# A change to a kernel

A Trainium2 kernel in raw Bass. Each change is traced through the code before it is run; then its result is given, and at the end why.

## The inputs

From the reference program:

~~~python
D_MODEL = 1024
BATCH = 1
SEQ = 2048
DEPTH = 1
CTX_LEN = 256
GRID_W = 64
D_MIX = D_MODEL
D_MLSTM = D_MIX // 2
D_HYENA = D_MIX - D_MLSTM
MLSTM_HEADS = 4
MLSTM_HEAD_DIM = D_MLSTM // MLSTM_HEADS
MLSTM_CHUNK = 64
N_GATES = 4 * MLSTM_HEADS
SHORT_CONV = 3
HYENA_ORDER = 2
FILTER_BANDS = 8
FILTER_EMB = 1 + 2 * FILTER_BANDS
FILTER_HIDDEN = 64
DECAY_TARGET = 1e-2
FAST_DECAY_PCT = 0.3
SLOW_DECAY_PCT = 1.5
MIN_DECAY = math.log(DECAY_TARGET) / SLOW_DECAY_PCT
MAX_DECAY = math.log(DECAY_TARGET) / FAST_DECAY_PCT
RMS_EPS = 1e-6
SPLIT_SIZES = [2 * D_MLSTM, D_MLSTM, D_MLSTM, D_MLSTM, N_GATES, (HYENA_ORDER + 1) * D_HYENA, D_HYENA]
D_IN = sum(SPLIT_SIZES)
kernel_name = "hybrid_mlstm_hyena_prefix_dit"
~~~

The reference program's inputs, by name, type and shape:

~~~text
x: float32 [1, 2048, 1024]
c: float32 [1, 1024]
ctx: float32 [1, 256, 1024]
c_ctx: float32 [1024]
w_mod: float32 [1, 1024, 3072]
b_mod: float32 [1, 3072]
pre_gain: float32 [1, 1024]
post_gain: float32 [1, 1024]
w_in: float32 [1, 1024, 4624]
b_gates: float32 [1, 16]
conv_qk_w: float32 [1, 3, 1024]
conv_qk_b: float32 [1, 1024]
mh_gain: float32 [1, 512]
hy_conv_w: float32 [1, 3, 1536]
hy_conv_b: float32 [1, 1536]
filt_w1: float32 [1, 17, 64]
filt_b1: float32 [1, 64]
filt_freq: float32 [1, 2, 64]
filt_w2: float32 [1, 64, 64]
filt_b2: float32 [1, 64]
filt_w3: float32 [1, 64, 1024]
filt_bias: float32 [1, 2, 512]
w_out: float32 [1, 1024, 1024]
~~~

## The kernel

This version passes the check below. Parts that the changes do not touch are left out, as marked.

~~~python
from collections import namedtuple
from contextlib import ExitStack
import math
import numpy as np
import concourse.bass as bass
from concourse import mybir
from concourse.alu_op_type import AluOpType as ALU
ACT = mybir.ActivationFunctionType
AX = mybir.AxisListType
F32 = mybir.dt.float32
F32R = mybir.dt.float32r
P = 128
D = 1024
KD = D // P
T_LAT, T_CTX = 2048, 256
T_ALL = T_CTX + T_LAT
NT_CTX, NT_LAT = T_CTX // P, T_LAT // P
NT = NT_CTX + NT_LAT
ROW = 64
HEADS = 4
# ... lines 21 to 38 left out
def sem_maker(nc, ctx):
    return lambda name: ctx.enter_context(nc.semaphore(name))
def mem_makers(nc, ctx):
    sb = lambda name, shape, dt=F32: ctx.enter_context(nc.sbuf_tensor(name, shape, dt))
    ps = lambda name, shape, dt=F32: ctx.enter_context(nc.psum_tensor(name, shape, dt))
    return sb, ps
def spread(src):
    return src.partition_broadcast(P)
# ... lines 47 to 65 left out
ROOT_D = float(math.sqrt(D))
N_MOD = 8
HC = HEADS * NT
QUARTER = 32
# ... lines 70 to 78 left out
X_AT = 32768
HANDED_BYTES = 81920
class Opening:
    def __init__(self, nc, ctx, base):
        sem = sem_maker(nc, ctx)
        at = lambda name, shape, offset, dt=F32: nc.alloc_sbuf_tensor_at(name, shape, dt, offset=base + offset)
        self.layer = at("layer", [P, 2, HALF_T], 0, F32R)
        self.w3 = at("w3", [P, 2 * P], 8192)
        self.w3_hi = at("w3_hi", [P, 2 * P], 9216, F32R)
        self.w3_lo = at("w3_lo", [P, 2 * P], 10240, F32R)
        self.fb = at("fb", [P, 2, P], 11264)
        self.window = at("window", [P, N2, P], 12288)
        self.xin = at("xin", [P, T_LAT], X_AT)
# ... lines 92 to 105 left out
def project(nc, d, s, svec, ident, hidden, opening):
    with ExitStack() as ctx:
        sb, ps = mem_makers(nc, ctx)
        sem = sem_maker(nc, ctx)
# ... lines 110 to 116 left out
        work = sb("work", [P, 3 * D])
# ... lines 118 to 122 left out
        modrow = [work[:, 2 * D + i * TILE:2 * D + (i + 1) * TILE] for i in range(2)]
        svec_wide = hidden[:, 0:KD * QUARTER].rearrange("p (k m) -> p k m", k=KD)
        quarters = hidden[:, KD * QUARTER:KD * QUARTER + 2]
        second = sb("second", [P, D])
# ... lines 127 to 134 left out
        power = sb("power", [P, 2])
# ... lines 136 to 142 left out
        gate_row, post_row = gate_rows[:, 0:D], gate_rows[:, D:2 * D]
# ... lines 144 to 156 left out
        rows = [work[:, 0:D], work[:, D:2 * D]] + \
            [stage[:, 2, :, :].rearrange("p k n -> p (k n)")[:, i * D:(i + 1) * D] for i in range(2)]
# ... lines 159 to 194 left out
        gate_in = sem("gate_in")
# ... lines 196 to 222 left out
        def _(sp):
            def load_x(j):
                src = d["ctx"][j * P:(j + 1) * P, :] if j < NT_CTX else d["x"][(j - NT_CTX) * P:(j - NT_CTX + 1) * P, :]
                sp.dma_start(rows[row_of(j)], src).then_inc(x_loaded[row_of(j)], 16)
# ... lines 227 to 263 left out
            def load_gate(c):
# ... lines 265 to 268 left out
                sp.dma_start(stage_g, d["w_mod"][N_MOD + c]).then_inc(gate_in, 16)
            def row_transfers(n):
# ... lines 271 to 282 left out
                if n == ENDS_OUT:
                    sp.wait_ge(dve_row, 6)
                    for dr in range(2):
                        end = P - 1 if dr == 0 else 0
                        sp.dma_start(s["small"][dr, 0], bsum[:, dr, end:end + 1]).then_inc(ends_out, 16)
                        sp.dma_start(s["small"][dr, 1], mrow[:, dr, end:end + 1]).then_inc(ends_out, 16)
                if n == CHAIN_IN:
                    sp.wait_ge(ends_out, 64)
                    for dr in range(2):
                        sp.dma_start(chain[:, dr, :, :], s["small"][dr, 0:2].rearrange("w (h c) -> h w c", h=HEADS))\
                          .then_inc(ends_in, 16)
                if n == MPREV_OUT:
                    sp.wait_ge(dve_row, 10)
                    for dr in range(2):
                        sp.dma_start(s["small"][dr, 2].rearrange("(h c) -> h c", h=HEADS), mp[:, dr, :])\
                          .then_inc(mprev_out, 16)
                if n == MPREV_IN:
                    sp.wait_ge(mprev_out, 32)
                    for dr in range(2):
                        sp.dma_start(mprev[:, dr:dr + 1], s["small"][dr, 2]).then_inc(mprev_in, 16)
# ... lines 303 to 306 left out
                if n == ROWS_OUT:
                    sp.wait_ge(dve_row, 13)
                    sp.wait_ge(act_row, 6)
                    for dr in range(2):
                        sp.dma_start(s["rows"][dr], mrow[:, dr, :]).then_inc(rows_out, 16)
                        sp.dma_start(s["small"][dr, 3], wcol[:, dr:dr + 1]).then_inc(rows_out, 16)
                if n == GATE_OUT:
                    sp.wait_ge(gate_row_step, 3)
                    sp.dma_start(s["gate"], gate_row).then_inc(gate_out, 16)
# ... lines 316 to 327 left out
            for n, (t0, width) in enumerate([CTX_T] + LAT_T, G0):
# ... lines 329 to 332 left out
            for i, (t, c0, width) in enumerate(pair_steps(NT)):
# ... lines 334 to 360 left out
            for g in range(2):
                load_after(13 + 2 * g, 1)
                for i, (t, c0, width) in enumerate(pair_steps(NT_LAT)):
                    if i == EDGE:
                        load_after(14 + 2 * g, 0)
                    store(bank_free, n + 1, s["ozh"][g, t, :, c0:c0 + width], n % 4, width)
# ... lines 367 to 385 left out
        def _(pe):
            def turn(j):
# ... lines 388 to 391 left out
                for k in range(KD):
                    mm = pe.transpose(turned_bank(j, k), rows[row_of(j)][:, k * P:(k + 1) * P], ident[:, :])
# ... lines 394 to 402 left out
            for c in range(N_MOD):
                pe.wait_ge(mod_loaded[c], 16)
                for k in range(KD):
                    at = k % 4 * QUARTER
                    mm = pe.matmul(bank[c // 2][at:at + QUARTER, c % 2 * SLOT:(c % 2 + 1) * SLOT], svec_wide[:, k, :],
# ... lines 408 to 450 left out
            for n, (t0, width) in enumerate([CTX_T] + LAT_T, G0):
# ... lines 452 to 462 left out
            def turn_rows():
                pe.wait_ge(act_row, 6)
                for dr in range(2):
                    for w, row in enumerate((arow, wsrow, emrow)):
# ... lines 467 to 470 left out
            for i, (t, c0, width) in enumerate(pair_steps(NT)):
                if i == EDGE:
                    weights(4)
                for c in GATE_SUMS.get(n, ()):
# ... lines 475 to 497 left out
            for g in range(2):
                weights(13 + 2 * g)
                for i, (t, c0, width) in enumerate(pair_steps(NT_LAT)):
# ... lines 501 to 515 left out
        def _(act):
            act.wait_ge(first_in, 32)
            act.activation(svec[:, :, :], cvec[:, :, :], ACT.Silu).then_inc(svec_ready, 1)
            def square(j):
                act.wait_ge(x_loaded[row_of(j)], 16 * rows_before(j))
                act.activation(h_lo[:, :, bass.ts(j, P)], rows[row_of(j)].rearrange("p (k t) -> p k t", k=KD),
                               ACT.Square, accum_out=sumsq[:, j:j + 1]).then_inc(ssq_ready, 1)
            def modulate(j):
                stream = int(j < NT_CTX)
# ... lines 525 to 602 left out
            for n, (t0, width) in enumerate([CTX_T] + LAT_T, G0):
# ... lines 604 to 623 left out
            for i, (t, c0, width) in enumerate(pair_steps(NT)):
# ... lines 625 to 654 left out
            for g, func in enumerate((ACT.Sigmoid, ACT.Silu)):
                split(14 + 2 * g, 0, g + 8, n)
                for i, (t, c0, width) in enumerate(pair_steps(NT_LAT)):
# ... lines 658 to 678 left out
        def _(pool):
            def root(j):
                pool.wait_ge(ssq_ready, j + 1)
                pool.tensor_tensor(rstd[:, j:j + 1], sumsq[:, j:j + 1], power[:, 1:2], ALU.add)\
                    .then_inc(eps_added, 1)
                pool.wait_ge(eps_added, j + 1)
                pool.tensor_tensor(rstd[:, j:j + 1], rstd[:, j:j + 1], power[:, 0:1], ALU.pow)\
# ... lines 686 to 691 left out
            pool.memset(power[:, 0:1], -0.5).then_inc(power_set, 1)
            pool.memset(power[:, 1:2], D * EPS).then_inc(power_set, 1)
# ... lines 694 to 706 left out
        def _(dve):
            def normalise(j):
                dve.wait_ge(rstd_ready, j + 1)
                dve.tensor_scalar(rows[row_of(j)], rows[row_of(j)], rstd[:, j:j + 1], None, ALU.mult)\
# ... lines 711 to 746 left out
            def modulate(j):
                stream = int(j < NT_CTX)
# ... lines 749 to 764 left out
            def taps(n, slot, c, r, width, blk, rows):
                dve.wait_ge(raw_ready, c + 1)
                dve.wait_ge(bank_free, n + 1)
                u = raw[r][:, 0:width].rearrange("p (a b) -> p a b", a=rows)
                y = res[slot][:, 0:width].rearrange("p (a b) -> p a b", a=rows)
                e = width // rows
# ... lines 771 to 799 left out
            def accumulate_gate(c):
                dve.wait_ge(gate_in, 16 * (c + 1))
# ... lines 802 to 907 left out
                                                    fcol[:, 2 * layer + 1:2 * layer + 2], ALU.add, ALU.mult)
                        if step == 1:
                            ins = dve.tensor_scalar(k, a, 1.0 / (2 * math.pi), MAGIC, ALU.mult, ALU.add)
                        elif step == 2:
                            ins = dve.tensor_scalar(k, k, -MAGIC, None, ALU.add)
                        elif step in (3, 4):
                            ins = dve.scalar_tensor_tensor(a, k, -(TWO_PI_A, TWO_PI_B)[step - 3], a, ALU.mult, ALU.add)
                        elif step == 5:
                            ins = dve.tensor_scalar(a, a, PI_DOWN, -PI_DOWN, ALU.min, ALU.max)
                        ins.then_inc(hid_step[j], 1)
            for i, done in enumerate((O0, O0 + NT_LAT, O0 + A_TILES, O0 + A_TILES + NT_LAT, Z0)):
                split(14 + i, i % 2, done)
                if i % 4 == 0:
                    reduced(i // 4)
            dve.wait_ge(opening.layer_hi, 2)
            layer, w3_hi = opening.layer, opening.w3_hi
            for e in range(2):
                high, low = (slice(h * HALF_P, (h + 1) * HALF_P) for h in (e, 1 - e))
                dve.tensor_tensor(layer[low, e, :], hidden[high, :], layer[high, e, :].bitcast(F32), ALU.subtract)\
                   .then_inc(opening.layer_lo, 1)
            dve.wait_ge(opening.w3_high, 1)
            dve.tensor_tensor(opening.w3_lo[:, :], opening.w3[:, :], w3_hi[:, :].bitcast(F32), ALU.subtract)\
               .then_inc(opening.w3_low, 1)
# ... lines 931 to 937 stand in the diff
        at = lambda name, shape, offset: nc.alloc_sbuf_tensor_at(name, shape, F32, offset=base + offset)
        self.kq = at("kq", [P, SLOTS, HEADS, P], 0)
        self.v1 = at("v1", [P, SLOTS, HEADS, V1], 8192)
        self.cols = at("cols", [P, 2, 3, HC], 16448)
        self.mpb = at("mpb", [P, 2, HC], 18176)
        self.wc = at("wc", [P, 2, HC], 18752)
        self.mask = at("mask", [P, 2, P], 19328)
# ... lines 945 to 953 stand in the diff
    def load_kv(self, sp, s, c):
        slot = c % SLOTS
        sp.dma_start(self.kq[:, slot], s["k"][c]).then_inc(self.kv_in[slot], 16)
        sp.dma_start(self.v1[:, slot, :, 0:DH], s["v"][c].rearrange("p (h v) -> p h v", h=HEADS))\
          .then_inc(self.kv_in[slot], 16)
    def load(self, sp, d, s):
        self.load_kv(sp, s, 0)
        sp.dma_start(self.cols[:, :, :, :].rearrange("p d w r -> p (d w r)"), s["cols"]).then_inc(self.cols_in, 16)
        for dr in range(2):
            sp.dma_start(self.wc[:, dr, :], spread(s["small"][dr, 3])).then_inc(self.wc_in, 16)
        self.load_kv(sp, s, 1)
        sp.dma_start(self.gain[:, :], d["gaincol"]).then_inc(self.wo_in, 16)
        for half in range(2):
            cut = slice(half * HEADS, (half + 1) * HEADS)
# ... lines 968 to 976 stand in the diff
        sem = sem_maker(nc, ctx)
        y_hi = sb("y_hi", [P, KD, P], F32R)
        sb("early_m", [P, LAYER_BYTES // 4])
        yh = sb("yh", [P, 2, HEADS, P])
# ... lines 981 to 989 stand in the diff
        rinv = sb("rinv", [P, 2, HEADS])
        sumsq = sb("sumsq_o", [P, 2, 2])
# ... lines 992 to 998 stand in the diff
        CB = sb("CB", [P, NT_LAT + 1, HEADS, V1])
        late = nc.alloc_sbuf_tensor_at("late", [P, 6 * D], F32, offset=early.raw_offset)
        y_lo = nc.alloc_sbuf_tensor_at("y_lo", [P, KD, P], F32R, offset=early.raw_offset + 4 * 6 * D)
        wib = nc.alloc_sbuf_tensor_at("wib", [P, 2, HEADS, P], F32, offset=early.raw_offset + 4 * 7 * D)
        x = late[:, 0:2 * D].rearrange("p (b n) -> p b n", b=2)
        E = late[:, 2 * D:3 * D].rearrange("p (d h t) -> p d h t", d=2, h=HEADS)
# ... lines 1005 to 1010 stand in the diff
        h = kw[:, 0, 0]
        yb = kw[:, 0, 1]
        squared_heads = kw[:, 1, 0]
        squared_out = [kw[:, 1, c].rearrange("p h t -> p (h t)") for c in range(2)]
        psS = ps("psS", [P, HEADS, P])
        psY = ps("psY", [P, HEADS, P])
        psK = [psS, psY]
        psN = ps("psN", [P, 4, TILE])[:, :, 0:2 * V1].rearrange("p (d a) (b v) -> p d a b v", d=2, b=2)
# ... lines 1019 to 1025 stand in the diff
        wo_low_h = sem("wo_low_h")
        kv_in = early.kv_in
        k_turned = sem("k_turned")
        kwf_ready = sem("kwf_ready")
        kwb_ready = sem("kwb_ready")
        uf_ready = sem("uf_ready")
        ub_ready = sem("ub_ready")
        cf_ready = sem("cf_ready")
        ub_taken = sem("ub_taken")
        cb_ready = sem("cb_ready")
        step_in = [sem(f"step_in{i}") for i in range(2)]
        fin_in = [sem(f"fin_in{i}") for i in range(2)]
# ... lines 1038 to 1044 stand in the diff
        q_scaled = sem("q_scaled")
        s_ready = sem("s_ready")
        p_ready = sem("p_ready")
        num_ready = sem("num_ready")
        den_step = sem("den_step")
        h_step = sem("h_step")
        h_ready = sem("h_ready")
        gated = sem("gated")
        zz_ready = sem("zz_ready")
        ssq_ready = sem("ssq_ready_m")
        guard_added = sem("guard_added")
        rinv_ready = sem("rinv_ready")
        y_ready = sem("y_ready")
        y_turned = sem("y_turned")
        ym_hi = sem("ym_hi")
        ym_lo = sem("ym_lo")
        yh_hi = sem("yh_hi")
        yh_lo = sem("yh_lo")
        hy_summed = sem("hy_summed")
        acc_ready = sem("acc_ready")
        squared = sem("squared_o")
        z_ready = sem("z_ready")
        root_step = sem("root_step")
        res_ready = sem("res_ready")
        block = ctx.enter_context(nc.Block())
        def column(dr, which, c, hd):
            return cols[:, dr, which, c + hd * NT:c + hd * NT + 1]
        def decay(dr, c, hd):
            return wc[:, dr, c + hd * NT:c + hd * NT + 1]
        def backward_done(c):
            return c + 1 if c < 2 else c
        def lat(n):
            return LAST - n
        def kv_slot(n):
            return (n + 1) % 2
        def steps_in(n):
            return (48 if n % 2 else 16) + 80 * (n // 2)
        def scaled_q(n):
            return z[:, 1].rearrange("p (d h t) -> p d h t", d=2, h=HEADS) if n == 1 else wib
        @block.sync
        def _(sp):
            def load_kv(c):
                sp.wait_ge(uf_ready, c - SLOTS + 1)
                sp.wait_ge(ub_ready, backward_done(c - SLOTS))
                early.load_kv(sp, s, c)
# ... lines 1090 to 1098 stand in the diff
                sp.wait_ge(ub_ready, backward_done(c))
                sp.dma_start(qT[:, kv_slot(n)], s["q"][lat(n)]).then_inc(step_in[n % 2], 16)
# ... lines 1101 to 1115 stand in the diff
                b = n % 2
                if n >= 2:
                    sp.wait_ge(yh_lo, n - 1)
                sp.dma_start(yh[:, b], s["y"][lat(n)]).then_inc(yh_in[b], 16)
            def load_x(n):
                b = n % 2
                if n < 2:
                    sp.wait_ge(wo_low_m, HEADS)
                sp.dma_start(x[:, b], d["x"][bass.ts(lat(n), P), :]).then_inc(x_in[b], 16)
            def store(n):
                b = n % 2
                sp.wait_ge(res_ready, n + 1)
# ... lines 1128 to 1147 stand in the diff
                if 0 < n < LAST:
                    load_step(n + 1)
                    load_fin(n + 1)
                    load_yh(n + 1)
                if n >= 2:
                    store(n - 2)
                if n < NT_LAT:
                    load_x(n)
            for b in range(2):
                sp.wait_ge(out_done[b], 16 * (NT_LAT // 2))
        @block.gpsimd
        def _(pool):
            pool.memset(v1[:, :, :, DH:V1], 1.0).then_inc(const_set, 1)
            pool.memset(power[:, 0, :], -0.5).then_inc(const_set, 1)
            pool.memset(power[:, 1, :], DH * EPS).then_inc(const_set, 1)
# ... lines 1163 to 1169 stand in the diff
                    pool.wait_ge(p_ready, n)
                else:
# ... lines 1172 to 1179 stand in the diff
            def scale_q(n, dr):
                pool.wait_ge(wi_ready, 2 * n + dr + 1)
                if n == 0:
                    pool.wait_ge(step_in[0], steps_in(0))
                w = scaled_q(n)[:, dr]
# ... lines 1185 to 1191 stand in the diff
                pool.tensor_tensor(zg[:, b], og[:, b], zg[:, b], ALU.mult).then_inc(zz_ready, 1)
            def head_root(n):
                b = n % 2
                pool.wait_ge(ssq_ready, n + 1)
                pool.tensor_tensor(rinv[:, b, :], ssq[:, b, :], power[:, 1, :], ALU.add).then_inc(guard_added, 1)
                pool.wait_ge(guard_added, n + 1)
                pool.tensor_tensor(rinv[:, b, :], rinv[:, b, :], power[:, 0, :], ALU.pow).then_inc(rinv_ready, 1)
            def out_root(n):
                b = n % 2
                if n >= 2:
                    pool.wait_ge(res_ready, n - 1)
                pool.wait_ge(squared, 2 * n + 2)
                pool.tensor_tensor(root[:, b:b + 1], sumsq[:, b, 0:1], sumsq[:, b, 1:2], ALU.add).then_inc(root_step, 1)
                pool.wait_ge(root_step, 3 * n + 1)
                pool.tensor_tensor(root[:, b:b + 1], root[:, b:b + 1], power_o[:, 1:2], ALU.add).then_inc(root_step, 1)
# ... lines 1207 to 1213 stand in the diff
                low_wo(k)
            cover(0)
            for dr in range(2):
                scale_q(0, dr)
            cover(1)
            for dr in range(2):
                scale_q(1, dr)
            for n in range(1, NT_LAT + 2):
                if 1 < n < NT_LAT:
                    scale_q(n, 0)
                if 0 < n <= NT_LAT:
                    gates(n - 1)
                if 1 < n < NT_LAT:
                    scale_q(n, 1)
                if 0 < n <= NT_LAT:
                    head_root(n - 1)
                if n + 1 < NT_LAT:
                    cover(n + 1)
                if n >= 2:
                    out_root(n - 2)
        @block.tensor
        def _(pe):
            def turn_k(c):
                pe.wait_ge(kv_in[c % SLOTS], 32 * (c // SLOTS) + 32)
# ... lines 1238 to 1268 left out
            def scores(n):
                slot = kv_slot(n)
                pe.wait_ge(step_in[n % 2], steps_in(n))
# ... lines 1272 to 1316 left out
            def turn_y(n):
                pe.wait_ge(y_ready, n + 1)
# ... lines 1319 to 1337 left out
        def _(act):
            act.wait_ge(early.cols_in, 16)
            def weigh_forward(c):
                act.wait_ge(k_turned, c + 1)
                if c >= 2:
                    act.wait_ge(uf_ready, c - 1)
                for hd in range(HEADS):
                    ins = act.activation(kw[:, c % 2, 0, hd, :], psK[c % 2][:, hd, :], ACT.Copy,
                                         scale=column(0, 1, c, hd))
                ins.then_inc(kwf_ready, 1)
            def take_backward(c):
                slot = {0: NT_LAT - 1, 1: NT_LAT}.get(c, c - 3)
                act.wait_ge(ub_ready, backward_done(c))
                act.copy(CB[:, slot].rearrange("p (a b) v -> p a b v", a=2), psN[:, 1]).then_inc(ub_taken, 1)
            def scale_gain():
                act.wait_ge(early.wo_in, 48)
                act.activation(gains[:, :], gain[:, :], ACT.Copy, scale=float(math.sqrt(DH))).then_inc(gains_ready, 1)
            def high_wo(k):
                act.wait_ge(early.wo_in, 48)
                if k < HEADS:
                    if k == 0:
                        act.wait_ge(early.y_out, 16 * GROUPS)
                    act.wait_ge(gains_ready, 1)
                    act.activation(w_hi[:, k, :], raw[:, k, :], ACT.Copy, scale=gains[:, k:k + 1])\
                       .then_inc(wo_high, 1)
                else:
                    act.copy(w_hi[:, k, :], raw[:, k, :]).then_inc(wo_high, 1)
            def inter(n, dr):
# ... lines 1366 to 1377 stand in the diff
                    ins = act.activation(scaled_q(n)[:, dr, hd, :], mb[:, b, dr, hd, :], ACT.Exp, scale=-1.0, bias=m)
                ins.then_inc(wi_ready, 1)
            def weights(n, dr):
                act.wait_ge(masked, 2 * n + dr + 1)
                for hd in range(HEADS):
                    ins = act.activation(E[:, dr, hd, :], E[:, dr, hd, :], ACT.Exp, scale=-1.0,
                                         bias=column(dr, 0, lat(n) + NT_CTX, hd))
                ins.then_inc(e_ready, 1)
            def squares(n):
                b = n % 2
                act.wait_ge(gated, n + 1)
                for hd in range(HEADS):
                    ins = act.activation(squared_heads[:, hd, :], og[:, b, hd, :], ACT.Square, accum_out=ssq[:, b, hd:hd + 1])
                ins.then_inc(ssq_ready, 1)
            def out_squares(n):
                b = n % 2
                act.wait_ge(acc_ready, n + 1)
                if n >= 2:
                    act.wait_ge(root_step, 3 * n - 3)
                act.wait_ge(ssq_ready, min(n + 2, NT_LAT))
                for c in range(2):
                    act.activation(squared_out[c], acc[:, c, :], ACT.Square, accum_out=sumsq[:, b, c:c + 1]).then_inc(squared, 1)
            def high_hyena(n):
                act.wait_ge(yh_in[n % 2], 16 * (n // 2) + 16)
                if n:
                    act.wait_ge(hy_summed, n)
                act.copy(y_hi[:, HEADS:KD, :], yh[:, n % 2]).then_inc(yh_hi, 1)
            def high_mlstm(n):
                act.wait_ge(y_turned, n + 1)
                if n:
                    act.wait_ge(acc_ready, n)
                act.copy(y_hi[:, 0:HEADS, :], psY[:, :, :]).then_inc(ym_hi, 1)
            for c in range(NT):
                if c < NT - 1:
                    weigh_forward(c)
                if c >= 1 and c - 1 != 2:
                    take_backward(c - 1)
# ... lines 1415 to 1421 stand in the diff
                    inter(0, c - (NT - 2))
            take_backward(NT - 1)
            high_hyena(0)
            for dr in range(2):
                inter(1, dr)
            for n in range(NT_LAT + 2):
                if 1 < n < NT_LAT:
                    for dr in range(2):
                        inter(n, dr)
                if 0 < n <= NT_LAT:
                    squares(n - 1)
                if 1 < n <= NT_LAT:
                    high_hyena(n - 1)
                if n + 1 < NT_LAT:
# ... lines 1436 to 1444 stand in the diff
            dve.wait_ge(early.cols_in, 16)
            def weigh_backward(c):
                if c < NT - 1:
                    dve.wait_ge(kwf_ready, c + 1)
                else:
                    dve.wait_ge(k_turned, c + 1)
                if c >= 2:
                    dve.wait_ge(ub_ready, backward_done(c - 2))
                w = cols[:, 1, 1, :].rearrange("p (h c) -> p h c", h=HEADS)[:, :, c:c + 1]
                dve.tensor_tensor(kw[:, c % 2, 1], psK[c % 2][:, :, :], w.to_broadcast([P, HEADS, P]), ALU.mult)\
                   .then_inc(kwb_ready, 1)
            def forward(c):
                dve.wait_ge(uf_ready, c + 1)
                if c == 0:
                    dve.tensor_copy(CF[:, 1].rearrange("p (a b) v -> p a b v", a=2), psN[:, 0]).then_inc(cf_ready, 1)
                    return
                dve.wait_ge(cf_ready, c)
                old = CF[:, 1] if c == 1 else CF[:, c - 2]
                for hd in range(HEADS):
                    ins = dve.scalar_tensor_tensor(CF[:, c - 1, hd, :], old[:, hd, :], decay(0, c, hd),
# ... lines 1465 to 1481 stand in the diff
                    dve.wait_ge(ub_taken, 2)
                else:
                    dve.wait_ge(ub_taken, NT - 1)
                    dve.wait_ge(cb_ready, done - 1)
                for hd in range(HEADS):
# ... lines 1487 to 1493 stand in the diff
                if n:
                    dve.wait_ge(gated, n)
                floor = cols[:, :, 2, :].rearrange("p d (h c) -> p d h c", h=HEADS)[:, :, :, c]
                floor = floor.rearrange("p d (a b) -> p d a b", a=2)
                size = psN[:, :, :, :, DH]
                dn = den[:, :, :].rearrange("p d (a b) -> p d a b", a=2)
                dve.scalar_tensor_tensor(dn, size, -1.0, floor, ALU.mult, ALU.max).then_inc(den_step, 1)
                dve.wait_ge(den_step, 3 * n + 1)
                dve.tensor_tensor(dn, size, dn, ALU.max).then_inc(den_step, 1)
                dve.wait_ge(den_step, 3 * n + 2)
                dve.reciprocal(den[:, :, :], den[:, :, :]).then_inc(den_step, 1)
                dve.wait_ge(den_step, 3 * n + 3)
                dve.tensor_tensor(h.rearrange("p (a b) v -> p a b v", a=2), psN[:, 0, :, :, 0:DH],
                                  dn[:, 0].unsqueeze(3).to_broadcast([P, 2, 2, DH]), ALU.mult).then_inc(h_step, 1)
                dve.wait_ge(h_step, n + 1)
                for hd in range(HEADS):
                    ins = dve.scalar_tensor_tensor(h[:, hd, :], psN[:, 1, hd // 2, hd % 2, 0:DH],
                                                   den[:, 1, hd:hd + 1], h[:, hd, :], ALU.mult, ALU.add)
                ins.then_inc(h_ready, 1)
            def products(n):
                dve.wait_ge(s_ready, n + 1)
                dve.wait_ge(e_ready, 2 * n + 2)
                if n:
                    dve.wait_ge(num_ready, n)
                for dr in range(2):
                    ins = dve.tensor_tensor(pm[:, dr], psS[:, :, :], E[:, dr], ALU.mult)
                ins.then_inc(p_ready, 1)
            def low_mlstm(n):
                dve.wait_ge(ym_hi, n + 1)
                dve.tensor_tensor(y_lo[:, 0:HEADS, :], psY[:, :, :], y_hi[:, 0:HEADS, :].bitcast(F32), ALU.subtract)\
                   .then_inc(ym_lo, 1)
            def low_hyena(n):
                dve.wait_ge(yh_hi, n + 1)
                if n == 0:
                    dve.wait_ge(wo_low_h, HEADS)
                dve.tensor_tensor(y_lo[:, HEADS:KD, :], yh[:, n % 2], y_hi[:, HEADS:KD, :].bitcast(F32), ALU.subtract)\
                   .then_inc(yh_lo, 1)
            def outputs(n):
                b = n % 2
                dve.wait_ge(rinv_ready, n + 1)
                dve.wait_ge(zz_ready, n + 1)
                if n:
                    dve.wait_ge(y_turned, n)
                dve.tensor_tensor(yb, zg[:, b], rinv[:, b, :].unsqueeze(2).to_broadcast([P, HEADS, DH]), ALU.mult)\
                   .then_inc(y_ready, 1)
            def gate_out(n):
                b = n % 2
# ... lines 1541 to 1547 stand in the diff
                    dve.tensor_tensor(z[:, b, cut], acc[:, c, :], gate[:, cut], ALU.mult).then_inc(z_ready, 1)
            def residual(n):
                b = n % 2
                dve.wait_ge(root_step, 3 * n + 3)
                dve.wait_ge(z_ready, 2 * n + 2)
                dve.wait_ge(x_in[b], 16 * (n // 2) + 16)
                dve.scalar_tensor_tensor(z[:, b], z[:, b], root[:, b:b + 1], x[:, b], ALU.mult, ALU.add)\
                   .then_inc(res_ready, 1)
            for n in range(NT_LAT + 2):
                if 0 < n <= NT_LAT:
                    heads_out(n - 1)
                if n >= 2:
                    low_mlstm(n - 2)
                if n < NT_LAT:
                    products(n)
                if n == 0:
                    low_hyena(0)
                if 1 < n <= NT_LAT:
                    low_hyena(n - 1)
                if n < LAST:
                    backward(lat(n) + NT_CTX, lat(n))
                if 0 < n <= NT_LAT:
                    outputs(n - 1)
                if n >= 2:
# ... lines 1572 to 1577 left out
F_TILES = N2 // 4
ROW_TILES = NQ // 4
W_TILES = N2 // 2
HALF_P = P // 2
# ... lines 1582 to 1607 left out
def back_tiles(o):
    rows, back = [(o, "back_rows", t) for t in range(ROW_TILES)], [(o, "back", t) for t in range(F_TILES)]
    return rows[0:4] + back[0:1] + rows[4:5] + back[1:2] + rows[5:6] + back[2:4]
# ... lines 1611 to 1632 left out
    tiles = in_time_tiles("P") + signal_tiles("P", "turn") + [("P", "norm", 0)] + signal_tiles(0, "x_outer")
    tiles += filter_outer_tiles("P") + [("P", "norm", 1)] + filter_rows_tiles("P") + inner_pairs("P", None)
# ... lines 1635 to 1652 left out
def placed(tiles, start, earlier):
    places, free, counts = {}, dict(earlier), {"act": 0, "dve": 0}
    for i, tile in enumerate(tiles):
        e, bank = taker(tile), bank_at(start + i)
        counts[e] += 1
        places[tile] = Place(i + 1, bank, e, counts[e], free.get(bank))
# ... lines 1659 to 1661 left out
IN_GROUP, LEFT_BY_GROUP = placed(GROUP, 0, LEFT)
IN_TAIL, _ = placed(TAIL, 0, LEFT)
assert LEFT == LEFT_BY_GROUP
def hyena(nc, d, s, ident, hidden, opening, early):
    with ExitStack() as ctx:
        sb, ps = mem_makers(nc, ctx)
        sem = sem_maker(nc, ctx)
# ... lines 1669 to 1679 left out
        assert nc.sbuf_base == early.raw_offset
# ... lines 1681 to 1684 left out
        assert nc.sbuf_base == early.raw_offset + HANDED_BYTES - X_AT
        x2 = sb("x2", [P, T_LAT])
# ... lines 1687 to 1722 left out
        y_out = early.y_out
        block = ctx.enter_context(nc.Block())
        def in_opening(g, tile):
            return tile[0] == "P" or g == 0
# ... lines 1727 to 1736 left out
        def wait_taken(engine, g, tile, groups_ago=0):
            at = IN_GROUP[tile] if groups_ago else place(g, tile)
            e = at.taken_by
            if in_opening(g, tile):
                engine.wait_ge(taken[e], at.count)
            else:
                wait_count(engine, taken[e], g, TAKEN[e], FIRST[e] + at.count - groups_ago * TAKEN[e])
# ... lines 1744 to 1746 left out
        def wait_bank(g, tile):
            at = place(g, tile)
            if at.before:
                e, n = at.before
# ... lines 1751 to 1754 left out
            return at.bank
        @block.sync
        def _(sp):
# ... lines 1758 to 1781 left out
            def body(g, ahead):
# ... lines 1783 to 1796 left out
                else:
                    early.load(sp, d, s)
# ... lines 1799 to 1826 left out
        def _(pe):
# ... lines 1828 to 1860 left out
            def inner_tile(g, u, stage, rows, src, t):
                wait_taken(pe, g, (u, rows, t))
# ... lines 1863 to 1891 left out
            def back_tile(g, o, t):
                wait_taken(pe, g, (o, "back_rows", (6 * t + 5) // 4))
                dst = bank[wait_bank(g, (o, "back", t))]
                for half in range(2):
                    for b in (0, 2, 1):
                        at = 2 * P * half + HALF_P * b
                        mm = pe.matmul(dst[:, at:at + P], Ai[:, 6 * t + 3 * half + b, :], back[:, b, :],
# ... lines 1899 to 1909 left out
                turn_tile(0, "P", xin, t)
# ... lines 1911 to 1922 left out
                outer_tile(0, ("P", "f_outer", t), f[:, 0], t)
# ... lines 1924 to 1927 left out
                inner_tile(0, "P", "f_inner", "f_rows", A2f, t)
# ... lines 1929 to 2080 left out
        def _(dve):
# ... lines 2082 to 2097 left out
            def weigh(g, u, loads):
                wait_count(dve, group_in, g, 32, 32 * loads)
                for t in range(W_TILES):
                    src = by_order[wait_filled(dve, g, (u, "in_time", t))]
                    at = slice(2 * t, 2 * t + 2)
                    dve.tensor_tensor(f[:, :, at, :].rearrange("p o n c -> p n o c"), src,
                                      window[:, at, :].unsqueeze(2).to_broadcast([P, 2, 2, P]),
# ... lines 2105 to 2138 left out
            def products(g, o, t):
# ... lines 2140 to 2142 left out
                src, at = by_four[wait_filled(dve, g, (o, "x_inner", t))], slice(4 * t, 4 * t + 4)
                re, im = slice(0, HALF_P), slice(HALF_P, P)
                dve.tensor_tensor(prod[:, at, :], src, H[:, 0, at, :], ALU.mult)
                dve.tensor_tensor(crossed[im, t % 2], src[re], H[re, 1, at, :], ALU.mult)
                dve.scalar_tensor_tensor(crossed[re, t % 2], src[im], -1.0, H[im, 1, at, :], ALU.mult, ALU.mult)\
# ... lines 2148 to 2197 left out
def build(nc, d, out, stages=("project", "hyena", "output")):
    scratch = {
        "gates": (P, T_ALL), "k": (NT, P, HEADS, P), "q": (NT_LAT, P, HEADS, P), "v": (NT, P, CH),
        "hy": (3 * GROUPS, P, T_LAT),
        "ozh": (2, NT_LAT, P, CH), "zh": (GROUPS, P, T_LAT), "rows": (2, HEADS * NT, P), "small": (2, 4, HEADS * NT),
        "gate": (1, D), "cols": (P, 6 * HC),
# ... lines 2204 to 2206 left out
    with ExitStack() as ctx:
        svec = ctx.enter_context(nc.sbuf_tensor("svec", [P, KD, 2], F32))
        ident = ctx.enter_context(nc.sbuf_tensor("ident", [P, P], F32))
        with nc.sbuf_tensor("hidden", [P, HALF_T], F32) as hidden:
            handed = nc.sbuf_base
            opening, early = Opening(nc, ctx, handed), Early(nc, ctx, handed)
            project(nc, d, s, svec, ident, hidden, opening)
            if "hyena" in stages:
                hyena(nc, d, s, ident, hidden, opening, early)
        if "output" in stages:
            mixer(nc, d, s, out, ident, early)
# ... lines 2218 to 2267 left out
def lay_out(a):
# ... lines 2269 to 2277 left out
    for kind in range(4):
        at = slice(32 * kind, 32 * kind + HEADS)
        w_gate[:, :, at] = g[:, kind * HEADS:(kind + 1) * HEADS].reshape(KD, P, HEADS).transpose(1, 0, 2)
        gbias[at, 0] = a["b_gates"][0, kind * HEADS:(kind + 1) * HEADS]
    wm = a["w_mod"][0].reshape(KD, P, 3 * D // SLOT, SLOT).transpose(2, 1, 0, 3)
# ... lines 2283 to 2290 left out
    before = row[:, None] <= row[None, :]
    far = np.float32(1e30)
    out = {
        "x": a["x"][0], "ctx": a["ctx"][0],
        "cvec": np.stack([columns(a["c"][0]), columns(a["c_ctx"])], 2),
        "w_mod": wm, "bmod": columns(a["b_mod"][0, :2 * D]), "bgate": a["b_mod"][0, 2 * D:][None],
# ... lines 2297 to 2299 left out
        "mask": np.stack([np.where(before, 0, far), np.where(before.T, 0, far)], 1).astype(np.float32),
# ... lines 2301 to 2307 left out
        "w_out": a["w_out"][0].reshape(KD, P, D).transpose(1, 0, 2),
    }
    return {k: np.ascontiguousarray(v) for k, v in out.items()}
def kernel(**inputs):
# ... lines 2312 to 2317 left out
    out = nc.dram_tensor("out", (T_LAT, D), F32, kind="ExternalOutput").ap()
    build(nc, d, out)
    r = run_bass_kernel_spmd(nc, [arrays], core_ids=[0])
    return r.results[0]["out"].reshape(1, T_LAT, D)
~~~

## The check

Each version is built for the chip and then run in the instruction-level simulator with its race detector on. The run must end, and the outputs must be finite and agree with the reference within bounds. A version can fail by a data race, a semaphore race, a deadlock, NaN or inf, wrong values, a read of memory that it has not written, or a refusal by the build. The simulator fills memory that was never written with NaN and refuses most reads of bytes that still belong to an earlier tile. The race detector takes semaphore waits and drains, with what follows from them, as order. Queue order serves between TensorE's matmuls and transposes, except in the row-tile case below; on another engine it does not order a compute instruction's write after an earlier compute instruction's read, whatever the distance. It also counts as data races, when nothing orders them, two engines on one PSUM bank and 32-partition quadrant, reads included; two matmuls from different row tiles of one tiling mode into one bank and quadrant; and two Pool instructions in which different Q7 cores both read or both write the same 16 partitions, the cores being counted from each operand's start partition. A wait on an engine's compute instruction covers its earlier compute instructions. Most reads of SBUF or PSUM bytes last written under another tensor's name are refused, padding included.

## Change 1, to the kernel above

~~~diff
--- before.py
+++ after.py
@@ -931,7 +931,13 @@
 V1 = DH + 1
 LAST = NT_LAT - 1
 SLOTS = 4
-HIGH_WO = (2, 3, 4, 5, 6, 7, 8, 9)
+HIGH_WO = {2: 4, 3: 5, 4: 6, 5: 7, 6: 1, 7: 2, 8: 3, 9: 0}
+WO_NTH = {k: i + 1 for i, k in enumerate(HIGH_WO.values())}
+STEPS_IN = 160
+BACKWARD_AT = 13
+def rows_of(s, dr, t):
+    src = s["rows"][dr].rearrange("(h c) t -> c h t", h=HEADS)
+    return spread(src[t + NT_CTX:t + NT_CTX + 1].rearrange("c h t -> (c h) t"))
 class Early:
     def __init__(self, nc, ctx, base):
         sem = sem_maker(nc, ctx)
@@ -945,9 +951,13 @@
         self.gain = at("gain", [P, HEADS], 20352)
         self.raw_offset = base + X_AT
         self.raw = at("wo_raw", [P, KD, D], X_AT)
+        self.og = at("og", [P, 2, HEADS, P], X_AT + 32768)
+        self.zg = at("zg", [P, 2, HEADS, P], X_AT + 36864)
+        self.gate = at("gate", [P, D], X_AT + 40960)
+        self.mb = at("mb", [P, 2, 2, HEADS, P], X_AT + 45056)
         self.kv_in = [sem(f"kv_in{i}") for i in range(SLOTS)]
         self.wc_in = sem("wc_in")
-        self.mpb_in = sem("mpb_in")
+        self.steps_in = sem("first_steps_in")
         self.cols_in = sem("cols_in")
         self.wo_in = sem("wo_in")
         self.y_out = sem("y_out_h")
@@ -968,9 +978,15 @@
             sp.dma_start(self.raw[:, cut], d["w_out"][:, cut]).then_inc(self.wo_in, 16)
         self.load_kv(sp, s, 2)
         self.load_kv(sp, s, 3)
-        sp.dma_start(self.mask[:, :, :], d["mask"]).then_inc(self.mpb_in, 16)
+        sp.dma_start(self.mask[:, :, :], d["mask"]).then_inc(self.steps_in, 16)
         for dr in range(2):
-            sp.dma_start(self.mpb[:, dr, :], spread(s["small"][dr, 2])).then_inc(self.mpb_in, 16)
+            sp.dma_start(self.mpb[:, dr, :], spread(s["small"][dr, 2])).then_inc(self.steps_in, 16)
+        for dr in range(2):
+            sp.dma_start(self.mb[:, 0, dr], rows_of(s, dr, LAST)).then_inc(self.steps_in, 16)
+        for b in range(2):
+            sp.dma_start(self.og[:, b].rearrange("p h v -> p (h v)"), s["ozh"][0, LAST - b]).then_inc(self.steps_in, 16)
+            sp.dma_start(self.zg[:, b].rearrange("p h v -> p (h v)"), s["ozh"][1, LAST - b]).then_inc(self.steps_in, 16)
+        sp.dma_start(self.gate[:, :], spread(s["gate"][0])).then_inc(self.steps_in, 16)
 def mixer(nc, d, s, out, ident, early):
     with ExitStack() as ctx:
         sb, ps = mem_makers(nc, ctx)
@@ -981,9 +997,8 @@
         kw = sb("kw", [P, 2, 2, HEADS, P])
         assert nc.sbuf_base == early.raw_offset
         sb("raw_m", [P, KD * D])
-        og = sb("og", [P, 2, HEADS, P])
-        zg = sb("zg", [P, 2, HEADS, P])
-        gate = sb("gate", [P, D])
+        sb("steps_m", [P, 3 * D])
+        sb("mb_m", [P, 2 * D])
         gains = sb("gains", [P, HEADS])
         den = sb("den", [P, 2, HEADS])
         ssq = sb("ssq", [P, 2, HEADS])
@@ -992,7 +1007,6 @@
         root = sb("root_o", [P, 2])
         power = sb("power_m", [P, 2, HEADS])
         power_o = sb("power_o", [P, 2])
-        mb = sb("mb", [P, 2, 2, HEADS, P])
         w_hi = sb("wo_hi", [P, KD, D], F32R)
         w_lo = sb("wo_lo", [P, KD, D], F32R)
         CF = sb("CF", [P, NT_LAT, HEADS, V1])
@@ -1005,6 +1019,7 @@
         pm = late[:, 3 * D:4 * D].rearrange("p (d h t) -> p d h t", d=2, h=HEADS)
         z = late[:, 4 * D:6 * D].rearrange("p (b n) -> p b n", b=2)
         raw, mask, gain = early.raw, early.mask, early.gain
+        og, zg, gate, mb = early.og, early.zg, early.gate, early.mb
         cols, mpb, wc = early.cols, early.mpb, early.wc
         kq, v1 = early.kq, early.v1
         kT, qT = kq[:, 0:2], kq[:, 2:4]
@@ -1019,7 +1034,6 @@
         acc = ps("acc", [P, 2, TILE])
         grown = [psN[:, 0], acc[:, :, 0:2 * V1].rearrange("p a (b v) -> p a b v", b=2)]
         const_set = sem("const_set")
-        gate_in = sem("gate_in_m")
         gains_ready = sem("gains_ready")
         wo_high = sem("wo_high")
         wo_low_m = sem("wo_low_m")
@@ -1038,7 +1052,6 @@
         yh_in = [sem(f"yh_in{i}") for i in range(2)]
         x_in = [sem(f"xo_in{i}") for i in range(2)]
         out_done = [sem(f"out_done{i}") for i in range(2)]
-        first_rows_in = sem("first_rows_in")
         masked = sem("masked")
         e_ready = sem("e_ready")
         wi_ready = sem("wi_ready")
@@ -1090,9 +1103,7 @@
             def load_rows(n):
                 b, t = n % 2, lat(n)
                 for dr in range(2):
-                    src = s["rows"][dr].rearrange("(h c) t -> c h t", h=HEADS)
-                    sp.dma_start(mb[:, b, dr], spread(src[t + NT_CTX:t + NT_CTX + 1].rearrange("c h t -> (c h) t")))\
-                      .then_inc(step_in[b] if n else first_rows_in, 16)
+                    sp.dma_start(mb[:, b, dr], rows_of(s, dr, t)).then_inc(step_in[b], 16)
             def load_first_q(n):
                 c = NT - 3 - n
                 sp.wait_ge(uf_ready, c + 1)
@@ -1101,15 +1112,14 @@
             def load_step(n):
                 b, t, slot = n % 2, lat(n), kv_slot(n)
                 sp.wait_ge(num_ready, n - 1)
+                load_rows(n)
                 sp.dma_start(kT[:, slot], s["k"][t + NT_CTX]).then_inc(step_in[b], 16)
                 sp.dma_start(qT[:, slot], s["q"][t]).then_inc(step_in[b], 16)
                 sp.dma_start(v1[:, slot, :, 0:DH], s["v"][t + NT_CTX].rearrange("p (h v) -> p h v", h=HEADS))\
                   .then_inc(step_in[b], 16)
-                load_rows(n)
             def load_fin(n):
                 b, t = n % 2, lat(n)
-                if n >= 2:
-                    sp.wait_ge(y_ready, n - 1)
+                sp.wait_ge(y_ready, n - 1)
                 sp.dma_start(og[:, b].rearrange("p h v -> p (h v)"), s["ozh"][0, t]).then_inc(fin_in[b], 16)
                 sp.dma_start(zg[:, b].rearrange("p h v -> p (h v)"), s["ozh"][1, t]).then_inc(fin_in[b], 16)
             def load_yh(n):
@@ -1128,20 +1138,13 @@
                 sp.dma_start(out[bass.ts(lat(n), P), :], z[:, b]).then_inc(out_done[b], 16)
             for c in range(SLOTS, NT):
                 load_kv(c)
-                if c == 5:
+                if c == 7:
                     sp.wait_ge(early.y_out, 16 * GROUPS)
                     load_yh(0)
-                    load_rows(0)
-                if c == 7:
+                if c == 9:
                     load_rows(1)
-                if c == 9:
-                    load_fin(0)
-                if c == 11:
-                    sp.dma_start(gate[:, :], spread(s["gate"][0])).then_inc(gate_in, 16)
                 if c == 13:
                     load_yh(1)
-                if c == 15:
-                    load_fin(1)
             load_first_q(1)
             load_first_q(0)
             for n in range(NT_LAT + 2):
@@ -1163,7 +1166,7 @@
             pool.memset(power_o[:, 0:1], -0.5).then_inc(const_set, 1)
             pool.memset(power_o[:, 1:2], D * EPS).then_inc(const_set, 1)
             pool.wait_ge(const_set, 5)
-            pool.wait_ge(early.mpb_in, 48)
+            pool.wait_ge(early.steps_in, STEPS_IN)
             def cover(n):
                 b = n % 2
                 if n:
@@ -1172,8 +1175,6 @@
                     pool.wait_ge(wo_low_m, HEADS)
                 if n:
                     pool.wait_ge(step_in[b], steps_in(n))
-                else:
-                    pool.wait_ge(first_rows_in, 32)
                 for dr in range(2):
                     pool.tensor_tensor(E[:, dr], mb[:, b, dr],
                                        mask[:, dr:dr + 1, :].to_broadcast([P, HEADS, P]), ALU.add).then_inc(masked, 1)
@@ -1185,7 +1186,8 @@
                 pool.tensor_tensor(w, w, qT[:, kv_slot(n)], ALU.mult).then_inc(q_scaled, 1)
             def gates(n):
                 b = n % 2
-                pool.wait_ge(fin_in[b], 32 * (n // 2) + 32)
+                if n >= 2:
+                    pool.wait_ge(fin_in[b], 32 * (n // 2))
                 pool.wait_ge(h_ready, n + 1)
                 pool.tensor_tensor(og[:, b], h, og[:, b], ALU.mult).then_inc(gated, 1)
                 pool.wait_ge(gated, n + 1)
@@ -1207,7 +1209,7 @@
                 pool.wait_ge(root_step, 3 * n + 2)
                 pool.tensor_tensor(root[:, b:b + 1], root[:, b:b + 1], power_o[:, 0:1], ALU.pow).then_inc(root_step, 1)
             def low_wo(k):
-                pool.wait_ge(wo_high, k + 1)
+                pool.wait_ge(wo_high, WO_NTH[k])
                 pool.tensor_tensor(w_lo[:, k, :], raw[:, k, :], w_hi[:, k, :].bitcast(F32), ALU.subtract)\
                     .then_inc(wo_low_h, 1)
             for k in range(HEADS, KD):
@@ -1366,12 +1368,10 @@
                 b = n % 2
                 if n:
                     act.wait_ge(step_in[b], steps_in(n))
-                else:
-                    act.wait_ge(first_rows_in, 32)
                 if n > 1:
                     act.wait_ge(num_ready, n)
                 else:
-                    act.wait_ge(early.mpb_in, 48)
+                    act.wait_ge(early.steps_in, STEPS_IN)
                     act.wait_ge(wo_low_h, HEADS)
                 for hd in range(HEADS):
                     m = mpb[:, dr, lat(n) + NT_CTX + hd * NT:lat(n) + NT_CTX + hd * NT + 1]
@@ -1415,7 +1415,7 @@
                 if c == 1:
                     scale_gain()
                 if c in HIGH_WO:
-                    high_wo(HIGH_WO.index(c))
+                    high_wo(HIGH_WO[c])
                 if c in (NT - 4, NT - 3):
                     weights(0, c - (NT - 4))
                 if c in (NT - 2, NT - 1):
@@ -1436,9 +1436,11 @@
                     weights(n + 1, 0)
                 if n >= 2:
                     out_squares(n - 2)
+                if n == 1:
+                    high_mlstm(0)
                 if n + 1 < NT_LAT:
                     weights(n + 1, 1)
-                if 0 < n <= NT_LAT:
+                if 1 < n <= NT_LAT:
                     high_mlstm(n - 1)
         @block.vector
         def _(dve):
@@ -1465,17 +1467,9 @@
                                                    grown[c % 2][:, hd // 2, hd % 2, :], ALU.mult, ALU.add)
                 ins.then_inc(cf_ready, 1)
             def low_wo(k):
-                dve.wait_ge(wo_high, k + 1)
+                dve.wait_ge(wo_high, WO_NTH[k])
                 dve.scalar_tensor_tensor(w_lo[:, k, :], raw[:, k, :], gains[:, k:k + 1],
                                          w_hi[:, k, :].bitcast(F32), ALU.mult, ALU.subtract).then_inc(wo_low_m, 1)
-            dve.wait_ge(early.wc_in, 32)
-            for c in range(NT):
-                if c != 2:
-                    weigh_backward(c)
-                if c:
-                    forward(c - 1)
-                if c - 1 in HIGH_WO[:HEADS]:
-                    low_wo(HIGH_WO.index(c - 1))
             def backward(c, slot):
                 done = {0: 1}.get(c, NT_LAT + 3 - c)
                 if c == 0:
@@ -1487,7 +1481,16 @@
                     ins = dve.scalar_tensor_tensor(CB[:, slot - 1, hd, :], CB[:, slot, hd, :], decay(1, c, hd),
                                                    CB[:, slot - 1, hd, :], ALU.mult, ALU.add)
                 ins.then_inc(cb_ready, 1)
-            backward(0, NT_LAT)
+            dve.wait_ge(early.wc_in, 32)
+            for c in range(NT):
+                if c != 2:
+                    weigh_backward(c)
+                if c:
+                    forward(c - 1)
+                if HIGH_WO.get(c - 1, KD) < HEADS:
+                    low_wo(HIGH_WO[c - 1])
+                if c == BACKWARD_AT:
+                    backward(0, NT_LAT)
             def heads_out(n):
                 c = lat(n) + NT_CTX
                 dve.wait_ge(num_ready, n + 1)
@@ -1541,7 +1544,7 @@
                 if n >= 2:
                     dve.wait_ge(out_done[b], 16 * (n // 2))
                 if n == 0:
-                    dve.wait_ge(gate_in, 16)
+                    dve.wait_ge(early.steps_in, STEPS_IN)
                 for c in range(2):
                     cut = slice(c * TILE, (c + 1) * TILE)
                     dve.wait_ge(squared, 2 * n + c + 1)
~~~

### Trace

1. Hunks in order.
 - `HIGH_WO` becomes a dict from trip to k. `WO_NTH`, `STEPS_IN = 160`, `BACKWARD_AT = 13` and `rows_of` are new.
 - `Early` gains `og`, `zg`, `gate`, `mb` at X_AT + 32768, 36864, 40960, 45056. `mpb_in` becomes `steps_in`.
 - `Early.load` adds seven DMAs: mb slot 0 (2), og/zg (4), gate (1).
 - `mixer` replaces the four tensors by `steps_m` and `mb_m`, placed before `gains`, and drops `sb("mb")` after `power_o`.
 - `gate_in` and `first_rows_in` go.
 - `load_rows`, `load_step`, `load_fin` and the sync prologue change.
 - Pool: `steps_in` wait, `cover`, `gates`, `low_wo`. ACT: `inter`, `high_wo(HIGH_WO[c])`, `high_mlstm(0)` earlier. DVE: `low_wo`, prologue loop with `backward(0, NT_LAT)` at c = 13, `gate_out` wait.

2. `steps_in` total: mask 16, mpb 32, mb 32, og and zg 64, gate 16, which is 160. Every waiter uses `STEPS_IN`, the full sum, so no partial count can satisfy it. All the moved buffers read at n = 0 are covered: Pool waits before `cover(0)`, ACT in `inter(0)`, DVE in `gate_out(0)`.

3. `fin_in`: `gates(0)` and `gates(1)` rest on the Pool wait for 160. `load_fin` now runs only from `load_fin(n + 1)` with n ≥ 1. For n = 2, `fin_in[0]` needs 32 and gets 32; n = 3 the same on slot 1; n = 15 needs 224, from loads 3, 5, ..., 15, seven times 32. The counts agree.

4. `step_in`: `steps_in(0)` = 16 (the first q), `steps_in(1)` = 48 (rows 32 plus q 16), `steps_in(2)` = 96 (16 + 80). `load_step` still gives 16 times 5. Putting `load_rows(n)` first keeps it behind `sp.wait_ge(num_ready, n - 1)`. Step n-2's numerator follows that step's scaled q and masked E, so the old mb slot has been read.

5. `WO_NTH`: values run 4, 5, 6, 7, 1, 2, 3, 0, giving counts 1 to 8. Pool `low_wo(4..7)` waits for 1..4. DVE takes k = 1, 2, 3, 0 on c = 7..10, waiting for 5..8, and ACT issues those at c = 6..9, one trip earlier. `HIGH_WO.get(c - 1, KD) < HEADS` rejects 4..7 and missing trips. Does the moved order deadlock? ACT at c = 9 waits for `y_out`, which hyena's stores raise without the mixer. No cycle is found.

6. `backward(0, NT_LAT)` at DVE c = 13 waits `ub_taken` ≥ 2, raised by `take_backward(0)` and `(1)` on ACT trips 1 and 2. It touches CB[15] and CB[16]; later takes use c - 3, at most 14. `cb_ready` becomes 1, as before. Closed by `{0: NT_LAT - 1, 1: NT_LAT}.get(c, c - 3)`.

7. `high_mlstm(0)` now stands ahead of `weights(2, 1)`. Could PE need `weights(2, 1)` before turning y(0)? DVE at n = 2 runs `low_mlstm(0)` (needs `ym_hi` 1) before `products(2)`, so the second step's products already depended on `high_mlstm(0)`. Its inputs are `squares(0)`, earlier on ACT, then Pool and DVE work of trip 1, where `products(1)` needs `e_ready` 4, already issued. No cycle.

8. Bytes, relative to `raw_offset`. raw 0..32768, og ..36864, zg ..40960, gate ..45056, mb slot 0 45056..49152, mb slot 1 49152..53248. The mixer's `raw_m`, `steps_m`, `mb_m` sum to 53248, so they reserve the same bytes. In hyena, `assert nc.sbuf_base == early.raw_offset + HANDED_BYTES - X_AT` places `x2` at 49152..57344. The early load fills only mb slot 0, ending exactly at 49152, so it avoids `x2`. Which hyena buffers lie at 32768..49152, and the waits ahead of `early.load(sp, d, s)`, are left out; that point stays open.

9. mb slot 1 overlaps `x2`. `load_rows(1)` is at c = 9, behind `sp.wait_ge(early.y_out, 16 * GROUPS)` at c = 7 on the same queue. Closed for a y store still reading `x2`.

10. The small tensors move. Before, `gains` through `power_o` began at 32768 + 12288 = 45056, a few hundred bytes inside the handed range and below `x2`. Now they begin at 53248, inside `x2`'s 49152..57344. Who writes them early? Pool opens with `pool.memset(power[:, 0, :], -0.5)` and three more such memsets with no `y_out` wait. ACT writes `gains` at c = 1 after `wo_in` only. If the last y store still reads this range, nothing orders these writes after that read.

11. `w_hi` keeps its total offset, about 53248 plus the small ones, so w_hi[0] covers roughly 53.4K to 57.6K, w_hi[1] starts just past 57344, and w_hi[4] lies about 16K beyond the base. Formerly k = 0 came first, and `if k == 0: act.wait_ge(early.y_out, 16 * GROUPS)` held every later w_hi write, and through `wo_high` every w_lo write. Now k = 4..7 and 1..3 are written on c = 2..8 without it, as are w_lo[4..7] from Pool.

12. Where can the y source lie? The stores count one 16 per group, which fits one DMA of [P, T_LAT], 8192 bytes per partition; the store lines are left out. The wait before w_hi serves no DRAM read on ACT: it guards SBUF that a y store may still read. Can an 8192-byte source in that area be safe now? If it is `x2`, w_hi[0] overlaps its tail and is still guarded, but `power`, `power_o` and `gains` fall in it unguarded. If it lies from 57344 upward within w_hi or w_lo, it meets 4096-byte slices that no longer wait. Only a source outside this area leaves the change clean, and then the old guard had no SBUF purpose.

13. Does the block boundary cover it? Compute reads of `x2` have ended there, but the mixer's own `y_out` waits show that the stores may be outstanding. The Trainium skill's DMA page makes the full completion count the sign that a transfer is done; another engine's progress is not. Neither Pool's memset nor ACT's k = 4 copy has such a wait in its past.

14. Names and legality: mb, og, zg and gate are written and read under the Early names; the `_m` placeholders are never touched. No operand shape changes, and `rows_of` repeats the former access pattern. `late` still waits: E and x on `wo_low_m`, wib and z[:, 1] on `wo_low_h`.

15. Weighing: counts and wait cycles close. The leading fault is the lost `y_out` order, met first by Pool's opening memsets or ACT's `gains` in `x2`'s bytes, otherwise by w_hi[4..7] and w_hi[1..3]. Second is the early fill of 32768..49152, whose hyena readers are unseen. Since the y source's address is left out, the race is likely rather than proved; the forecast is a data race between the last y store and these early writes.

Verdict before the run: it fails with a data race (chance of passing: 39 in 100).

### Result

The version read memory that it had not written, or went out of bounds.

~~~text
RuntimeError: Attempt to read data for sbuf tensor x2 (id: 62) accessed memory that's potentially conflicting with
  - power_m (line 42, 
~~~

## Trying a fix

Step 10 found it: the message's `x2` (id: 62) is the likely y store source at 49152..57344, and `power_m`, on cut line 42, is Pool's memset near 53248. A repair must keep unguarded tensors out of `x2`; `w_hi[0]`, guarded by `y_out`, may share its tail.

~~~diff
--- before.py
+++ after.py
@@ -1000,4 +1000,6 @@
         sb("steps_m", [P, 3 * D])
         sb("mb_m", [P, 2 * D])
+        w_hi = sb("wo_hi", [P, KD, D], F32R)
+        w_lo = sb("wo_lo", [P, KD, D], F32R)
         gains = sb("gains", [P, HEADS])
         den = sb("den", [P, 2, HEADS])
@@ -1008,6 +1010,4 @@
         power = sb("power_m", [P, 2, HEADS])
         power_o = sb("power_o", [P, 2])
-        w_hi = sb("wo_hi", [P, KD, D], F32R)
-        w_lo = sb("wo_lo", [P, KD, D], F32R)
         CF = sb("CF", [P, NT_LAT, HEADS, V1])
         CB = sb("CB", [P, NT_LAT + 1, HEADS, V1])
~~~

`w_hi[0]` now fills 53248..57344, behind ACT's `y_out` wait, and `w_hi[1]` starts where `x2` ends. The small tensors, `gains` included, start at 118784, so no unguarded write meets `x2`. The space total and the address of `CF` stay, and no count changes. The risk is a y source beyond `x2`, or a fault in the early fill of 32768..49152, whose hyena readers are left out. A pass is likely. Chance of passing: 77 in 100.

The patched version passed the check.

The run confirms that the small tensors' place in `x2` was the fault; the patched version was not run on a chip. It cures it by moving bytes, adding no wait and giving up nothing of the change. Waits for `y_out` before the memsets and before the write of `gains` would also do. The try calls line 42 cut, but it is printed: it is the `sb = lambda ...` line of `mem_makers`. What is cut is the message after it, so the message may name more tensors than `power_m`. That `x2` is the y store's source is a guess at left-out lines.

## Why change 1 failed

The rule is the check's own: most reads of SBUF or PSUM bytes last written under another tensor's name are refused. Before the change the small tensors took 176 bytes from 45056, padding aside, below `x2`. The old `mb` after them did reach into `x2`, but its loads waited for `y_out`.

A chip would be harmed if the store reads late: the Trainium skill's DMA page takes only the full completion count as order, so the store could send -0.5 out as y.

The trace in hindsight. Steps 10 and 12 found the bytes and the missing `y_out` wait; step 15 rightly forecast a failure but named the wrong kind. It did not ask what the check does when the write lands first, although the memsets stand near the start of Pool's stream, with no `y_out` wait, while a store may still be outstanding.

Step 10 also misstates the opening: Pool first runs `pool.memset(v1[:, :, :, DH:V1], 1.0)`, then four memsets on `power` and `power_o`.

The alternative that step 15 names, `w_hi[4..7]` and `w_hi[1..3]` written without the wait (steps 11 and 12), also stands in the patched version, which passed. There `w_hi[0]` is the only slice of `w_hi` that reaches `x2`, and `k = 0` keeps the guard. The early fill that step 8 left open stands there too.

To carry over. When a repacking of SBUF shifts tensors into a region that an outstanding store may still read, list each one's first write and look for the completion wait before it; under this check, a write that lands first can make the later read a refused one rather than a reported race.
